# A change to a kernel

A Trainium2 kernel in raw Bass. Each change is traced through the code before it is run; then its result is given, and at the end why.

## The inputs

From the reference program:

~~~python
D_MODEL = 1024
BATCH = 1
SEQ = 512
DEPTH = 2
DEC_BATCH = 8
DEC_SEQ = 8
PAST_LEN = 4096
PAGE_SIZE = 128
N_MEM = 256
D_CONV = D_MODEL
CONV_W = 3
D_SG = D_MODEL
SG_GROUPS = 8
SG_GROUP_DIM = D_SG // SG_GROUPS
CHUNK = 128
X_HEADS = 4
X_HEAD_DIM = D_MODEL // X_HEADS
N_KEYS = 128
N_EXPERTS = N_KEYS * N_KEYS
PEER_HEADS = 8
PEER_TOPK = 16
PEER_QDIM = 256
PEER_HALF = PEER_QDIM // 2
PEER_BLOCK = 128
EPS = 1e-6
N_IN = 3 * D_CONV + 2 * D_SG + 2 * D_MODEL
SPLITS = (D_CONV, 2 * D_CONV, 3 * D_CONV, 3 * D_CONV + D_SG, 3 * D_CONV + 2 * D_SG,
          3 * D_CONV + 2 * D_SG + D_MODEL)
kernel_name = 'hybrid_conv_sgu_peer_decoder_step'
~~~

The reference program's inputs, by name, type and shape:

~~~text
x_prompt: float32 [1, 512, 1024]
x_sample: float32 [8, 8, 1024]
state_conv: float32 [2, 8, 2, 1024]
cache_mem_k: float32 [2, 8, 256, 4, 256]
cache_mem_v: float32 [2, 8, 256, 4, 256]
mem_prompt: float32 [1, 256, 1024]
g_mix: float32 [2, 1024]
w_in: float32 [2, 1024, 7168]
conv_w: float32 [2, 3, 1024]
w_a_out: float32 [2, 1024, 1024]
sg_ln_g: float32 [2, 1024]
sg_ln_b: float32 [2, 1024]
sg_w: float32 [2, 8, 128, 128]
sg_b: float32 [2, 8, 128]
w_b_out: float32 [2, 1024, 1024]
w_mix_o: float32 [2, 1024, 1024]
g_xattn: float32 [2, 1024]
g_mem: float32 [2, 1024]
w_xq: float32 [2, 1024, 1024]
w_xk: float32 [2, 1024, 1024]
w_xv: float32 [2, 1024, 1024]
w_xo: float32 [2, 1024, 1024]
g_ffn: float32 [2, 1024]
w_pq: float32 [2, 1024, 2048]
sub_keys: float32 [2, 8, 2, 128, 128]
peer_u: float32 [2, 16384, 1024]
peer_v: float32 [2, 16384, 1024]
g_final: float32 [1024]
~~~

## The kernel

This version passes the check below. Parts that the changes do not touch are left out, as marked.

~~~python
from contextlib import ExitStack
import concourse.bass as bass
from concourse import mybir
P = 128
DM = 1024
KC = DM // P
SEQ, NSEQ, NDEC = 512, 8, 8
NS = NSEQ * NDEC
GROUPS = [[(0, P), (1, P)], [(2, P), (3, P), (4, NS)]]
GC = 2 * P
NTILE = 5
DEPTH, CW = 2, 3
HEADS, HD, NMEM = 4, 256, 256
MC = NMEM // P
# ... lines 15 to 18 left out
UW = 512
SLOTS = 3
BLK = 4
UF = KC * UW
GRP = 4
NU, NV = 6, 6
WRING = 4
NDIAG = 6
TSLOT = 4
# ... lines 28 to 59 left out
    return sum(tile_picks(rows) for t, rows in GROUPS[p % 2])
# ... lines 61 to 77 left out
def pass_of_pick(m):
# ... lines 79 to 85 stand in the diff
        return last if i else 13.7 * n - last * (n - 1)
    def block(kind, a, owner):
        return [((kind, BLK * a + i), owner, 1, fm) for i in range(BLK)]
# ... lines 89 to 102 stand in the diff
        jobs += [(("zo",), "act", 2, 1)]
# ... lines 104 to 106 left out
    jobs += [(("mo", i), "dve", 2, tm(i, nt)) for i in range(nt)]
# ... lines 108 to 119 stand in the diff
    if g:
        jobs += [(("ss",), "act", 2, 5)]
    for c in range(KC):
        jobs += [(("o", c), "act", 1, 1)]
        if g and c == BESIDE:
            jobs += [(("pt", 2), "dve", 2, 2)]
# ... lines 126 to 132 stand in the diff
    for h in range(PH):
# ... lines 134 to 141 left out
def queries_before(h):
    if h == 0:
# ... lines 144 to 150 stand in the diff
        score = {("sc", h): (0, 0, 3, 8, 13, 18, 24, 29)[h] for h in range(PH)}
        at, out = 0, []
        for j in mine:
# ... lines 154 to 161 left out
    if carries(p):
        first, since = late, end - CLOSE
        for h in range(PH):
            after = [k for k, j in enumerate(mine) if j[0] == ("sc", h)][0] + 1
# ... lines 166 to 176 left out
def plan_jobs():
    jobs, index, bank, before, turn, ahead, starts = [], {}, {}, {}, {}, {}, {}
    spans = plan_sums()[1]
    held_by_sums = [(first + LAG, step)
# ... lines 181 to 187 stand in the diff
            name = (p, *name)
            index[name] = len(jobs)
            jobs.append((name, owner))
# ... lines 191 to 223 left out
def plan_units(index):
    units, last = [], []
    def add(p, kind, n, *job):
        units.append((p, kind, n))
        last.append(index[(p, *job)])
    def add_block(p, kind, a):
        add(p, kind, a, kind, BLK * a + BLK - 1)
    for p in range(2 * DEPTH):
        g = p % 2
        nt = len(GROUPS[g])
# ... lines 234 to 240 left out
                add_block(p, kind, a)
# ... lines 242 to 252 stand in the diff
            for b in range(0, NSEQ, 2):
                add(p, "vb", b // 2, "os", b + 1)
        for n in range(2):
            add(p, "xo", n, "xo", nt - 1)
        for a in range(PH // 2):
            add_block(p, "pq", a)
# ... lines 259 to 264 stand in the diff
def plan_sums():
    on_pe, spans = {}, []
    def span(first, after, step, keep=lambda m: True, bank=6):
# ... lines 268 to 280 left out
        for i, (t, rows) in enumerate(GROUPS[p % 2]):
# ... lines 282 to 287 left out
def decoder_step(nc, A, O):
    jobs, JOB, BANK, BEFORE, TURN, AHEAD, STARTS = plan_jobs()
# ... lines 290 to 296 left out
    dve_order = sorted(dve_turn)
# ... lines 298 to 304 stand in the diff
    with ExitStack() as ctx:
        def sb(name, shape, dt=F32):
            return ctx.enter_context(nc.sbuf_tensor(name, shape, dt))
        def sem(name):
            s = ctx.enter_context(nc.semaphore(name))
            sems.append(s)
            return s
        sems = []
        X = sb("X", [P, NTILE, DM])
# ... lines 314 to 319 left out
        urow = sb("urow", [P, NU, DM])
        vrow = sb("vrow", [P, NV, DM])
        KV = sb("KV", [P, 4 * DM])
        TMP = sb("TMP", [P, 1620])
        ident = sb("ident", [P, P])
        tri = sb("tri", [P, P])
# ... lines 326 to 328 left out
        eps = sb("eps", [P, 1])
# ... lines 330 to 335 left out
        std = sb("std", [P, 8])
        rstd = sb("rstd", [P, 8])
# ... lines 338 to 351 left out
        GV = sb("GV", [72, P])
# ... lines 353 to 366 left out
        SGB, LN_ROW, FFN_ROW = GV[0:KC, :], 32, 64
        mem = RB[:, 0:2 * DM].rearrange("p (m d) -> p m d", m=MC)
# ... lines 369 to 374 stand in the diff
        S = [RB[:, 0:2 * DM], KV[:, 0:2 * DM], RB[:, 2 * DM:3 * DM]]
        XN = RV[:, :].rearrange("p (t d) -> p t d", t=3)
        VT = XN
# ... lines 378 to 381 left out
        sgT = KV[:, 2 * DM:3 * DM].rearrange("p (g t) -> p g t", g=KC)
        sgT64 = KV[0:NS, 3 * DM:3 * DM + 8 * NS].rearrange("p (g t) -> p g t", g=KC)
        kT = KV[:, 0:2 * DM].rearrange("p (c n) -> p c n", c=KC)
        vmem = KV[:, 2 * DM:4 * DM].rearrange("p (m d) -> p m d", m=MC)
# ... lines 386 to 393 left out
        sgw = TMP[:, 0:DM].rearrange("p (g s) -> p g s", g=KC)
# ... lines 395 to 418 left out
        def streams_last(q):
            return peer_tiles[q][0] == 2 * DEPTH - 1
# ... lines 421 to 431 left out
        def pt(job, rows=P):
            return ps[0:rows, BANK[job]:BANK[job] + 2, :].rearrange("p a n -> p (a n)")
        def chunks(ap):
            return ap.rearrange("p (c n) -> p c n", c=KC)
# ... lines 436 to 438 left out
        dve_evac = sem("dve_evac")
        row_spent = sem("row_spent")
# ... lines 441 to 444 left out
        x_in = sem("x_in")
        x_rest = sem("x_rest")
        const_done = sem("const_done")
        par_in = sem("par_in")
        gat_in = sem("gat_in")
# ... lines 450 to 455 left out
        xn_done = sem("xn_done")
        ln_stat = sem("ln_stat")
        ln_std = sem("ln_std")
        vn_done = sem("vn_done")
        zl_done = sem("zl_done")
# ... lines 461 to 466 stand in the diff
        v_out = sem("v_out")
# ... lines 468 to 472 left out
        ffn_in = sem("ffn_in")
# ... lines 474 to 491 left out
        class Chain:
            def __init__(self, eng, s):
                self.eng, self.s, self.n = eng, s, 0
            def mark(self, ins):
                self.n += 1
                ins.then_inc(self.s, 1)
            def wait(self):
                self.eng.wait_ge(self.s, self.n)
            def link(self, ins):
                self.mark(ins)
                self.wait()
        def await_job(eng, name):
            eng.wait_ge(job_done, JOB[name] + 1)
        def await_evac(eng, name):
            eng.wait_ge({"act": act_evac, "dve": dve_evac, "row": row_spent}[owner[name]], TURN[name])
        def tiles_to(p, i):
            return sum(len(GROUPS[q % 2]) for q in range(p)) + i + 1
        def norms_to(p, n, i):
            return 3 * tiles_to(p, -1) + n * len(GROUPS[p % 2]) + i + 1
        def roots_to(p, n, part):
            return sum(len(norm_parts(q, k)) for q in range(p + 1) for k in range(3) if (q, k) < (p, n)) + part + 1
        def layer_of(p):
            return p // 2
# ... lines 515 to 526 left out
        def topk_steps(p, i, step):
            first, after = topk_window(p, i)
# ... lines 529 to 547 left out
        @block.sync
# ... lines 549 to 566 stand in the diff
                    sp.dma_start(state, A["state_conv"][l].rearrange("b j d -> (b j) d")).then_inc(st_in, 16)
                    for b in range(NSEQ):
                        sp.dma_start(sgw8[b * NDEC:(b + 1) * NDEC, :, :],
                                     A["sg_w"][l, :, 0:NDEC, 0:NDEC].rearrange("g t s -> t g s")).then_inc(sg8_in, 16)
                for i, g in enumerate(("sg_ln_g", "sg_ln_b")):
                    sp.dma_start(GV[LN_ROW + i * KC:LN_ROW + (i + 1) * KC, :], A[g][l].rearrange("(c p) -> c p", p=P)).then_inc(ln_in, 16)
                sp.dma_start(SGB, A["sg_b"][l]).then_inc(sgb_in, 16)
                sp.dma_start(GV[FFN_ROW:FFN_ROW + KC, :], A["g_ffn"][l].rearrange("(c p) -> c p", p=P)).then_inc(ffn_in, 16)
# ... lines 575 to 591 left out
            def store_memory(p, kind, src, name, s):
                l = layer_of(p)
                for m in range(MC):
                    await_evac(sp, (p, kind, m))
                    sp.dma_start(O[name][l, 0, m * P:(m + 1) * P].rearrange("p h e -> p (h e)"), src[:, m, :]).then_inc(s, 16)
                sp.wait_ge(s, 32 * (l + 1))
            def load_subkeys(p):
                sp.dma_start(skeys, A["sub_keys"][layer_of(p)].rearrange("h i n k -> n (h i) k")).then_inc(skeys_in, 16)
            asides = []
            for p in range(2 * DEPTH):
                if p:
                    asides.append((LAST_SC[p - 1], load_vectors, (p,)))
                if p % 2:
# ... lines 605 to 623 stand in the diff
                    while asides and JOB[asides[0][0]] < unit_last[i - SLOTS]:
                        job, aside, args = asides.pop(0)
                        await_job(sp, job)
                        aside(*args)
                    q, spent, part = units[i - SLOTS]
                    if spent in TOKEN_KINDS and part == 0:
                        sp.wait_ge(half_read, halves.index((q, spent)) + 1)
                    else:
                        sp.wait_ge(job_done, unit_last[i - SLOTS] + 1)
                if kind in ("kb", "vb"):
                    src = A["cache_mem_k" if kind == "kb" else "cache_mem_v"][layer_of(p), 2 * n:2 * n + 2]
                    src, dst = src.rearrange("b (m p) h e -> p (b m) (h e)", p=P), row_slot((p, kind, n))
                elif kind in TOKEN_KINDS:
                    name, part = cols[kind]
                    src = A[name][layer_of(p), n * 4 * P:(n + 1) * 4 * P, part * DM:(part + 1) * DM].rearrange("(k p) n -> p k n", p=P)
                    dst = row_slot((p, kind, n))
                else:
                    name, part = cols[kind]
                    c0 = part * DM + n * UW
                    src = A[name][layer_of(p), :, c0:c0 + UW].rearrange("(k p) n -> p k n", p=P)
                    dst = slot((p, kind, n))
# ... lines 645 to 649 left out
            for t in range(NTILE):
                sp.wait_ge(y_done, t + 1)
                dst = O["y_prompt"][0, t * P:(t + 1) * P, :] if t < 4 else O["y_sample"].rearrange("b l d -> (b l) d")
                src = final_place(t)
# ... lines 654 to 657 left out
        def _(pool):
# ... lines 659 to 675 left out
            tables = [A[name].rearrange("l n d -> (l n) d") for name in ("peer_u", "peer_v")]
            def gather(table, ring, slot, m):
                q, e = picks[m]
# ... lines 679 to 684 stand in the diff
                        pool.wait_ge(idx_done, turn_of_pick(m))
                    if m >= NU:
                        pool.wait_ge(u_read, m - NU + 1)
                    gather(tables[0], urow, m % NU, m).then_inc(u_in[m % NU], 16)
                if m >= LAG:
# ... lines 690 to 692 left out
                    gather(tables[1], vrow, v % NV, v).then_inc(v_in[v % NV], 16)
        @block.tensor
        def _(pe):
# ... lines 696 to 710 left out
            def peer_to(n):
                while summed[0] < len(on_pe_picks):
                    m = on_pe_picks[summed[0]]
                    if sum_step(m) >= n:
                        return
                    k = on_pe[m]
                    bank = spans[k][2]
                    if m in pe_first:
                        earlier = [j for j in range(k) if spans[j][2] == bank]
                        if earlier:
                            pe.wait_ge(merged, earlier[-1] + 1)
                        for b in (bank, bank + 1):
                            if b in holder:
                                await_evac(pe, holder.pop(b))
                    pe.wait_ge(diag_done, pe_turn[m] + 1)
                    pe.wait_ge(v_in[m % NV], 16 * (m // NV + 1))
                    for b in range(2):
                        o = pe.matmul(ps[:, bank + b, :], diag[:, pe_turn[m] % NDIAG, :],
                                      vrow[:, m % NV, b * 512:(b + 1) * 512],
                                      start=m in pe_first, stop=m in pe_last)
                    o.then_inc(v_on_pe, 1)
                    summed[0] += 1
# ... lines 733 to 735 left out
            def transposes(name, ins, rows_in, cols, step=P):
                begin(name)
                for i, a in enumerate(ins):
                    m = pe.transpose(ps[0:cols, BANK[name] + i * step // 512, i * step % 512:i * step % 512 + rows_in],
                                     a, ident[0:rows_in, 0:rows_in])
                end(m)
# ... lines 742 to 750 left out
            def project_tokens(p, kind, src, tiles):
                for i, rows in enumerate(tiles):
                    begin((p, kind, i))
                first, after = STARTS[p, kind, 0], AHEAD[p, kind, 0]
                whole = KC * (len(tiles) + 1) // 2
                past = 0
# ... lines 757 to 762 stand in the diff
                            past += 1
                            for a in range(2):
                                m = pe.matmul(ps[0:rows, BANK[p, kind, i] + a, :], src[:, k, i * P:i * P + rows],
                                              row_slot((p, kind, n))[:, k % 4, a * 512:(a + 1) * 512],
                                              start=(k == 0), stop=(k == KC - 1))
                        if not n and i + 1 == len(tiles):
                            m.then_inc(half_read, 1)
                        if n and i + 1 < len(tiles):
                            m.then_inc(job_done, 1)
                end(m)
            def spread(name, row, rows, first):
                begin(name)
                for c in range(KC):
                    at = row + first + c
                    m = pe.matmul(pt(name)[:, c * P:(c + 1) * P], ident[row:row + rows, at:at + 1].to_broadcast([rows, P]),
                                  GV[row:row + rows, :], start=True, stop=True)
                end(m)
            def trunk(p):
# ... lines 781 to 783 left out
                nt = len(tiles)
                def norm_transposes(n, first=0, after=nt):
                    for i in range(first, after):
                        rows = tiles[i][1]
# ... lines 788 to 812 stand in the diff
                if g:
                    pe.wait_ge(zl_done, KC * (l + 1))
                    transposes((p, "zo"), [zl[:, c, :] for c in range(KC)], P, 2 + 2 * NSEQ)
                pe.wait_ge(vn_done, tiles_to(p, nt - 1))
                pe.wait_ge(sgb_in, 16 * (p + 1))
                for c in range(KC):
# ... lines 819 to 827 stand in the diff
                        m = pe.matmul(out[:, GC:GC + NS], VT[0:NS, 2, c * P:(c + 1) * P], sgT64[:, c, :], start=False, stop=True)
                    end(m)
                made_by = {"oa": (p, "b", KC - 1), "ob": (p, "mx", KC - 1)}
                for a in range(2):
                    for kind, src in (("ga", hT), ("oa", F1), ("gb", hT), ("ob", F2)):
                        if a == 0 and kind in made_by:
                            await_evac(pe, made_by[kind])
                        for c in range(BLK * a, BLK * a + BLK):
                            project((p, kind, c), c, src)
                await_evac(pe, (p, "ob", KC - 1))
# ... lines 838 to 840 left out
                else:
                    pe.wait_ge(mem_norm, l + 1)
# ... lines 843 to 853 stand in the diff
                def prompt_scores(i):
                    begin((p, "s", i))
                    out = pt((p, "s", i))
                    for h in range(HEADS):
                        await_evac(pe, (p, "q", 2 * h + 1))
# ... lines 859 to 869 left out
                def sample_scores(b):
                    for m in range(MC):
                        await_evac(pe, (p, "kb", b, m))
# ... lines 873 to 877 left out
                                             start=(b == 0 and e == 0 and h % 2 == 0), stop=(b == NSEQ - 1 and e == 1 and h % 2 == 1))
# ... lines 879 to 884 stand in the diff
                if g:
                    key_transposes(1)
                prob_transposes(1, P)
                if g:
                    for b in BEFORE[p, "ss"]:
                        await_evac(pe, b)
# ... lines 891 to 909 left out
                if g:
                    out = pt((p, "os", 0), NS)
                    for b in range(NSEQ):
# ... lines 913 to 915 left out
                        for h in range(HEADS):
                            for m in range(MC):
                                last = pe.matmul(out[:, h * HD:(h + 1) * HD], pS[b][:, 2 * h + m, :],
                                                 cached(p, "vb", b)[:, m, h * HD:(h + 1) * HD],
                                                 start=(b == 0 and m == 0 and h % 2 == 0),
                                                 stop=(b == NSEQ - 1 and m == MC - 1 and h % 2 == 1))
                        end(last)
                    await_evac(pe, (p, "os", NSEQ - 1))
# ... lines 924 to 931 stand in the diff
                for i in range(2):
                    transposes((p, "sk", i), [skeys[:, 8 * i + j, :] for j in range(8)], P, P)
                norm_transposes(2, nt - 1)
                for h in range(PH):
# ... lines 936 to 938 left out
                    await_evac(pe, (p, "pq", 2 * h + 1))
# ... lines 940 to 951 left out
        def _(act):
            ch = Chain(act, act_chain)
            mine, seen, groups, diagonals = owned("act"), [], [0], [0]
# ... lines 955 to 987 left out
            def peer_to(n):
                while asides and asides[0][0] <= n:
                    step, aside, args = asides.pop(0)
                    groups_to(step)
                    aside(*args)
                groups_to(n)
# ... lines 994 to 1012 left out
            def diagonals_to(n):
                while diagonals[0] < len(on_pe_picks) and sum_step(on_pe_picks[diagonals[0]]) - DIAG_EARLY < n:
# ... lines 1015 to 1018 left out
                    act.activation(diag[:, pe_turn[m] % NDIAG, :], ident[:, :], ACT.Copy,
                                   scale=wts[:, m // GRP % WRING, m % GRP:m % GRP + 1]).then_inc(diag_done, 1)
# ... lines 1021 to 1027 left out
            def take(name):
                assert mine[len(seen)] == name, (mine[len(seen)], name)
                seen.append(name)
                finished(name)
            def evac(name, out, in_, func=ACT.Copy):
                take(name)
                act.activation(out, in_, func).then_inc(act_evac, 1)
            def trunk(p):
# ... lines 1036 to 1038 left out
                nt = len(tiles)
                def squares(n):
# ... lines 1041 to 1046 stand in the diff
                                finished((p, "mo", nt - 1))
# ... lines 1048 to 1054 left out
                        act.activation(std[:, first:after], ssq[:, first:after], ACT.Sqrt, bias=eps[:, :], scale=1.0 / DM).then_inc(sq_done, 1)
# ... lines 1056 to 1089 left out
                if not g:
                    emptied((p, "ob", KC - 1))
                    act.wait_ge(mem_in, 16 * (l + 1))
                    for m in range(MC):
                        ch.mark(act.activation(RB[:, (2 + m) * DM:(3 + m) * DM], mem[:, m, :], ACT.Square,
                                               accum_out=ssq[:, 5 + m:6 + m]))
# ... lines 1096 to 1111 stand in the diff
                def exps(i, rows, name):
                    take(name)
                    act.wait_ge(max_done, tiles_to(p, i))
# ... lines 1115 to 1124 left out
                def evac_keys(b):
                    for m in range(MC):
# ... lines 1127 to 1132 stand in the diff
                if g:
# ... lines 1134 to 1168 left out
            for p in range(2 * DEPTH):
# ... lines 1170 to 1179 stand in the diff
            ch = Chain(dve, dve_chain)
            mine, seen, steps = owned("dve"), [], [0]
            def finish(q):
                t, rows = peer_tiles[q][2:]
# ... lines 1184 to 1190 stand in the diff
                first, after, bank, step = spans[k]
                q = picks[after - 1][0]
# ... lines 1193 to 1197 left out
                dve.tensor_tensor(X[:, t, :], X[:, t, :], ps[:, bank:bank + 2, :].rearrange("p a n -> p (a n)"),
                                  ALU.add).then_inc(merged, 1)
# ... lines 1200 to 1232 left out
            def peer_to(n):
                while steps[0] < n:
                    m = steps[0]
                    if m < len(picks):
                        dot(m)
                    if m >= LAG and m - LAG not in on_pe:
                        sum_up(m - LAG)
                    steps[0] += 1
                    for k, (first, after, bank, step) in enumerate(spans):
                        if step == steps[0]:
                            merge(k)
                    aside_to(steps[0])
                    for t in range(NTILE - 1):
                        if steps[0] == final_steps(t)[1]:
                            final_tile(t)
# ... lines 1248 to 1271 left out
            def take(name):
                assert mine[len(seen)] == name, (mine[len(seen)], name)
                seen.append(name)
                peer_to(AHEAD[name])
                await_job(dve, name)
            def done(ins):
                ins.then_inc(dve_evac, 1)
# ... lines 1279 to 1310 left out
            def expert_ids(marks, h, nh, out, l):
# ... lines 1312 to 1314 left out
                ins = dve.scalar_tensor_tensor(out=whole, in0=keys[:, :, 0, :], scalar=float(NK), in1=keys[:, :, 1, :],
# ... lines 1316 to 1424 left out
            def trunk(p):
# ... lines 1426 to 1428 left out
                nt = len(tiles)
# ... lines 1430 to 1432 left out
                def scale(k, part):
                    first, after = norm_parts(p, k)[part]
                    dve.wait_ge(sq_done, roots_to(p, k, part))
                    ch.link(dve.reciprocal(rstd[:, first:after], std[:, first:after]))
                    for i in range(first, after):
# ... lines 1438 to 1444 stand in the diff
                        ins.then_inc(xn_done, 1)
                def evac_norm(k, i):
                    rows = tiles[i][1]
                    take((p, "n", k, i))
                    src = chunks(pt((p, "n", k, i)))[:, :, 0:rows]
                    dst = hT[:, :, i * P:i * P + rows]
                    done(dve.tensor_tensor(dst, src, gain(k).unsqueeze(2).to_broadcast([P, KC, rows]), ALU.mult))
                def add_to_x(kind, i):
                    t, rows = tiles[i]
# ... lines 1454 to 1468 stand in the diff
                                           tri64[:, :].unsqueeze(1).to_broadcast([NS, KC, NS]), ALU.mult))
# ... lines 1470 to 1475 stand in the diff
                        ch.mark(dve.bn_stats(bns[0:rows, i, j, :], VT[0:rows, i, j * 512:(j + 1) * 512]))
                    ch.wait()
# ... lines 1478 to 1492 stand in the diff
                def short_conv(c):
# ... lines 1494 to 1500 left out
                    ins = dve.tensor_tensor(z[:, 2:NZ], hp[:, 0:GC], f[:, 0:GC], ALU.mult)
                    if g:
# ... lines 1503 to 1505 left out
                        ins = dve.tensor_tensor(zs[:, :, 2:10], hp[:, GC:NM].rearrange("p (b n) -> p b n", b=NSEQ),
# ... lines 1507 to 1528 left out
                for a in range(2):
                    for c in range(BLK * a, BLK * a + BLK):
                        short_conv(c)
                    for c in range(BLK * a, BLK * a + BLK):
                        take((p, "b", c))
                        done(dve.tensor_tensor(F1[:, c, 0:n], pf((p, "b", c)), F1[:, c, 0:n], ALU.mult))
                emptied((p, "b", KC - 1))
# ... lines 1536 to 1541 stand in the diff
                for a in range(2):
# ... lines 1543 to 1557 left out
                if not g:
                    dve.wait_ge(mem_std, l + 1)
                    ch.link(dve.reciprocal(rstd[:, 5:7], std[:, 5:7]))
                    for m in range(MC):
                        ins = dve.tensor_scalar(mem[:, m, :], mem[:, m, :], rstd[:, 5 + m:6 + m], None, ALU.mult)
# ... lines 1563 to 1569 stand in the diff
                    if g and i == 1:
                        scale(1, 1)
                    evac_norm(1, i)
                def maxima(i, rows, name):
                    peer_to(AHEAD[name])
                    await_job(dve, name)
                    ch.link(dve.tensor_reduce(rmax[0:rows, i, :], pt(name, rows).rearrange("p (h m) -> p h m", h=HEADS), AX, ALU.max))
                    dve.tensor_scalar(nmax[0:rows, i, :], rmax[0:rows, i, :], -1.0 / 16.0, None, ALU.mult).then_inc(max_done, 1)
# ... lines 1578 to 1595 left out
                if g:
# ... lines 1597 to 1599 left out
                    await_job(dve, (p, "pt", 1))
# ... lines 1601 to 1604 left out
                    for b in range(NSEQ):
                        ins = dve.tensor_tensor(pS[b], chunks(pt((p, "pt", 2)))[:, :, 0:NS], only(b), ALU.mult)
# ... lines 1607 to 1621 stand in the diff
            ch.mark(dve.memset(eps[:, :], EPS))
            ch.mark(dve.memset(ssq[:, :], 1.0))
# ... lines 1624 to 1628 left out
            dve.sem_inc(const_done, 1)
# ... lines 1630 to 1644 left out
def kernel(**inputs):
# ... lines 1646 to 1651 left out
    for name in _INS:
        a = _np.ascontiguousarray(inputs[name])
        arrays[f"in_{name}_dram"] = a
        ins[name] = nc.dram_tensor(f"in_{name}_dram", a.shape, _mybir.dt.from_np(a.dtype), kind="ExternalInput").ap()
# ... lines 1656 to 1660 left out
~~~

## The check

Each version is built for the chip and then run in the instruction-level simulator with its race detector on. The run must end, and the outputs must be finite and agree with the reference within bounds. A version can fail by a data race, a semaphore race, a deadlock, NaN or inf, wrong values, a read of memory that it has not written, or a refusal by the build. The simulator fills memory that was never written with NaN and refuses most reads of bytes that still belong to an earlier tile.

## Change 1, to the kernel above

~~~diff
--- before.py
+++ after.py
@@ -79,7 +79,8 @@
     return max(p for p in range(2 * DEPTH) if pick_base(p) <= m)
 def groups_by_step(at):
     return min(at, STEPS_IN_ALL - LAG) // GRP
-def phase_jobs(g):
+def phase_jobs(p):
+    g = p % 2
     nt = len(GROUPS[g])
     fm, last = 8 * ncols(g) * 4 / 2290, 7.1
     def tm(i, n):
@@ -89,14 +90,17 @@
     jobs = [(("par",), "act", 1, 0.2)]
     if g:
         jobs += [(("st",), "act", 1, 1)]
-    jobs += [(("sw",), "dve", 2, 1)]
+    if p:
+        jobs += [(("sw",), "dve", 2, 1)]
     if g:
         jobs += [(("sw64",), "dve", 1, 1)]
     jobs += [(("n", 0, i), "dve", 2, 2 if i else 14) for i in range(nt)]
     jobs += [(("v", i), "act", 2, tm(i, nt)) for i in range(nt)]
+    if not p:
+        jobs += [(("sw",), "dve", 2, 1)]
     for a in range(2):
         jobs += block("c", a, "act")
-        if a == 0:
+        if a == 0 and p:
             jobs += [(("lg",), "dve", 2, 1), (("lb",), "dve", 2, 2 * nt)]
         jobs += block("h", a, "dve") + block("b", a, "dve") + block("u", a, "act")
     if g:
@@ -108,12 +112,16 @@
     if not g:
         jobs += [(("mt", m), "dve", 2, 1) for m in range(MC)]
         jobs += [(("k", m), "act", 2, tm(m, MC)) for m in range(MC)]
-        jobs += [(("vv", m), "act", 2, tm(m, MC)) for m in range(MC)]
+    values = [(("vv", m), "act", 2, tm(m, MC)) for m in range(MC)]
+    if not g and p:
+        jobs += values
     jobs += [(("kt", m), "act", 2, 1) for m in range(MC)]
     jobs += [(("n", 1, i), "dve", 2, 2 if i or g else 14) for i in range(nt)]
     jobs += [(("q", c), "act", 1, fm) for c in range(KC)]
     keys = [[(("kb", b, m), "act", 2, 2.6) for m in range(MC)] if g else [] for b in range(NSEQ)]
     jobs += [(("s", 0), "act", 2, 4), (("s", 1), "act", 2, 4)]
+    if not p:
+        jobs += values
     jobs += keys[0] + [(("pt", 0), "act", 2, 2)] + keys[1] + [(("pt", 1), "act", 2, 2)]
     for b in range(2, NSEQ):
         jobs += keys[b]
@@ -126,7 +134,8 @@
     if g:
         jobs += [(("os", b), "act" if b == NSEQ - 1 else "none", 2, 3.5) for b in range(NSEQ)]
         jobs += [(("ot",), "act", 1, 3)]
-    jobs += [(("fg",), "row", 2, 2)]
+    if p:
+        jobs += [(("fg",), "row", 2, 2)]
     jobs += [(("xo", i), "dve", 2, tm(i, nt)) for i in range(nt)]
     norms = [(("n", 2, i), "act", 2, 2) for i in range(nt)]
     jobs += norms[:-1] + [(("sk", 0), "act", 2, 2), (("sk", 1), "act", 2, 2)] + norms[-1:]
@@ -144,7 +153,7 @@
         return (0, 1)
     return tuple(range(2 if h == 1 else 2 * h + 2, min(2 * h + 4, 2 * PH)))
 def places(p):
-    mine = phase_jobs(p % 2)
+    mine = phase_jobs(p)
     late = [k for k, j in enumerate(mine) if j[0] == ("pq", 0)][0]
     early = [k for k, j in enumerate(mine) if j[0] == ("c", 0)][0]
     if p == 0:
@@ -181,7 +190,7 @@
                     for first, after, at, step in spans]
     user, counts, cursor = {}, {"act": 0, "dve": 0, "row": 0, "none": 0}, 0
     for p in range(2 * DEPTH):
-        mine = phase_jobs(p % 2)
+        mine = phase_jobs(p)
         place = places(p)
         names = [j[0] for j in mine]
         for k, (name, owner, width, cost) in enumerate(mine):
@@ -242,11 +251,14 @@
         for n in range(2):
             add(p, "mo", n, "mo", nt - 1)
         if not g:
-            for kind in ("k", "vv"):
+            for kind in ("k", "vv") if p else ("k",):
                 for n in range(2):
                     add(p, kind, n, kind, MC - 1)
         for a in range(2):
             add_block(p, "q", a)
+        if not p:
+            for n in range(2):
+                add(p, "vv", n, "vv", MC - 1)
         if g:
             for b in range(0, NSEQ, 2):
                 add(p, "kb", b // 2, "kb", b + 1, MC - 1)
@@ -259,6 +271,8 @@
     return units, last
 def norm_parts(p, n):
     nt = len(GROUPS[p % 2])
+    if p == 0 and n == 0:
+        return [(i, i + 1) for i in range(nt)]
     return [(0, nt)] if n == 0 or n == 1 and p % 2 == 0 else [(0, nt - 1), (nt - 1, nt)]
 def plan_peer():
     return [(p, i, t, rows) for p in range(2 * DEPTH) for i, (t, rows) in enumerate(GROUPS[p % 2])]
@@ -298,7 +312,7 @@
     pe_first = {min(m for m in on_pe if on_pe[m] == i): i for i in range(len(spans))}
     pe_last = {max(m for m in on_pe if on_pe[m] == i): i for i in range(len(spans))}
     tile_last = {m: q for m, (q, k) in enumerate(picks) if k == tile_picks(peer_tiles[q][3]) - 1}
-    width = {name: j[2] for p in range(2 * DEPTH) for name, j in (((p, *j[0]), j) for j in phase_jobs(p % 2))}
+    width = {name: j[2] for p in range(2 * DEPTH) for name, j in (((p, *j[0]), j) for j in phase_jobs(p))}
     units, unit_last = plan_units(JOB)
     UNIT = {u: i for i, u in enumerate(units)}
     owner = dict(jobs)
@@ -369,6 +383,9 @@
         memT = RB[:, 2 * DM:4 * DM].rearrange("p (c n) -> p c n", c=KC)
         ktok = RB[:, 0:2 * DM].rearrange("p (m d) -> p m d", m=MC)
         qT, oT = F1, F2
+        first_memT = urow[:, 0:2, :].rearrange("p s d -> p (s d)").rearrange("p (c n) -> p c n", c=KC)
+        first_ktok = urow[:, 2:4, :]
+        first_lg, first_lb, first_fg, first_bias = [vrow[:, i, :] for i in range(4)]
         spent = m16[:, :, :].rearrange("p (h i) n -> p h i n", i=2)
         sel = spent[:, :, 1, :]
         part_of = m16[:, :, :].bitcast(U16).rearrange("p (h i) n -> p h i n", i=2)[:, :, 0, :].rearrange("p h (j n) -> p h j n", j=2)
@@ -461,6 +478,8 @@
         zlo_out = sem("zlo_out")
         vn_out = sem("vn_out")
         mem_in = sem("mem_in")
+        spread_in = sem("spread_in")
+        x_second = sem("x_second")
         mem_std = sem("mem_std")
         mem_norm = sem("mem_norm")
         k_out = sem("k_out")
@@ -549,18 +568,27 @@
         def _(sp):
             def load_x(t):
                 x = A["x_prompt"][0, t * P:(t + 2) * P, :].rearrange("(t p) d -> p t d", p=P)
-                sp.dma_start(X[:, t:t + 2, :], x).then_inc(x_rest if t else x_in, 16)
+                sp.dma_start(X[:, t:t + 2, :], x).then_inc(x_rest, 16)
+            def load_first():
+                for t in range(2):
+                    sp.dma_start(X[:, t, :], A["x_prompt"][0, t * P:(t + 1) * P, :]).then_inc(x_second if t else x_in, 16)
+            def load_spread():
+                for dst, src in ((first_lg, A["sg_ln_g"][0]), (first_lb, A["sg_ln_b"][0]),
+                                 (first_bias, A["sg_b"][0].rearrange("g t -> (g t)")), (first_fg, A["g_ffn"][0])):
+                    sp.dma_start(dst, src.partition_broadcast(P)).then_inc(spread_in, 16)
             def load_sample():
                 sp.dma_start(X[0:NS, 4, :], A["x_sample"].rearrange("b l d -> (b l) d")).then_inc(x_rest, 16)
             def load_vectors(p):
                 load_early(p)
+                load_gating(p)
                 load_late(p)
             def load_early(p):
                 l = layer_of(p)
                 for i, g in enumerate(("g_mix", "g_xattn", "g_mem")):
                     sp.dma_start(PAR[i * KC:(i + 1) * KC, :], A[g][l].rearrange("(c p) -> c p", p=P)).then_inc(par_in, 16)
                 sp.dma_start(PAR[3 * KC:6 * KC, :], A["conv_w"][l].rearrange("j (c p) -> (j c) p", p=P)).then_inc(par_in, 16)
-                sp.dma_start(sgw, A["sg_w"][l].rearrange("g t s -> t g s")).then_inc(gat_in, 16)
+            def load_gating(p):
+                sp.dma_start(sgw, A["sg_w"][layer_of(p)].rearrange("g t s -> t g s")).then_inc(gat_in, 16)
             def load_late(p):
                 l = layer_of(p)
                 if p % 2:
@@ -605,19 +633,24 @@
                     asides.append(((p, "zo"), store_values, (p,)))
                 asides.append(((p, "ob", KC - 1), load_memory, (p,)))
                 if not p % 2:
-                    asides.append(((p, "k", MC - 1), store_memory, (p, "k", ktok, "new_mem_k_p", k_out)))
+                    asides.append(((p, "k", MC - 1), store_memory, (p, "k", ktok if p else first_ktok, "new_mem_k_p", k_out)))
+                if not p % 2 and p:
                     asides.append(((p, "vv", MC - 1), store_memory, (p, "vv", vmem, "new_mem_v_p", v_out)))
                 asides.append(((p, "ss") if p % 2 else (p, "s", 1), load_subkeys, (p,)))
+                if not p:
+                    asides.append(((p, "vv", MC - 1), store_memory, (p, "vv", vmem, "new_mem_v_p", v_out)))
             cols = {"c": ("w_in", 1), "h": ("w_in", 2), "b": ("w_in", 0), "u": ("w_in", 3), "v": ("w_in", 4),
                     "ga": ("w_in", 5), "gb": ("w_in", 6), "oa": ("w_a_out", 0), "ob": ("w_b_out", 0),
                     "mo": ("w_mix_o", 0), "k": ("w_xk", 0), "vv": ("w_xv", 0), "q": ("w_xq", 0),
                     "xo": ("w_xo", 0), "pq": ("w_pq", 0)}
             halves = [(q, spent) for q, spent, part in units if spent in TOKEN_KINDS and part == 0]
-            load_x(0)
+            load_first()
             load_early(0)
             for i, (p, kind, n) in enumerate(units):
                 if i == 2:
+                    load_gating(0)
                     load_late(0)
+                    load_spread()
                     load_x(2)
                     load_sample()
                 if i >= SLOTS:
@@ -679,6 +712,7 @@
                 return pool.indirect_dma_start(
                     ring[:, slot, :], None, table,
                     bass.IndirectOffsetOnAxis(ap=idx[:, q % TSLOT, e:e + 1], axis=0))
+            pool.wait_ge(k_out, 32)
             for m in range(STEPS_IN_ALL):
                 if m < len(picks):
                     if m == 0 or turn_of_pick(m) > turn_of_pick(m - 1):
@@ -757,6 +791,8 @@
                 for n in range(2):
                     await_unit((p, kind, n))
                     for i, rows in enumerate(tiles):
+                        if kind == "v" and not n:
+                            await_evac(pe, (p, "n", 0, i))
                         for k in range(4 * n, 4 * n + 4):
                             if past < whole:
                                 peer_to(first + (after - first) * past // whole)
@@ -788,25 +824,30 @@
                         pe.wait_ge(xn_done, norms_to(p, n, i))
                         src = norm_rows(p, n, i)
                         transposes((p, "n", n, i), [src[0:rows, c * P:(c + 1) * P] for c in range(KC)], rows, P)
-                    if after == nt:
+                    if n and after == nt:
                         await_evac(pe, (p, "n", n, nt - 1))
                 pe.wait_ge(par_in, 64 * (p + 1))
                 transposes((p, "par"), [PAR[:, :]], 6 * KC, P)
                 if g:
                     pe.wait_ge(st_in, 16 * (l + 1))
                     transposes((p, "st"), [state[:, c * P:(c + 1) * P] for c in range(KC)], 2 * NSEQ, P, 2 * NSEQ)
-                pe.wait_ge(gat_in, 16 * (p + 1))
-                transposes((p, "sw"), [sgw[:, c, :] for c in range(KC)], P, P)
+                def gating_transposes():
+                    pe.wait_ge(gat_in, 16 * (p + 1))
+                    transposes((p, "sw"), [sgw[:, c, :] for c in range(KC)], P, P)
+                if p:
+                    gating_transposes()
                 if g:
                     pe.wait_ge(sg8_rep, l + 1)
                     transposes((p, "sw64"), [sgw64[:, c, :] for c in range(KC)], NS, NS, NS)
                 norm_transposes(0)
                 project_tokens(p, "v", hT, [rows for t, rows in tiles])
+                if not p:
+                    gating_transposes()
                 for a in range(2):
                     for kind in "chbu":
                         for c in range(BLK * a, BLK * a + BLK):
                             project((p, kind, c), c, hT)
-                        if kind == "c" and a == 0:
+                        if kind == "c" and a == 0 and p:
                             pe.wait_ge(ln_in, 32 * (p + 1))
                             spread((p, "lg"), LN_ROW, 2 * KC, 0)
                             spread((p, "lb"), LN_ROW, 2 * KC, KC)
@@ -819,9 +860,10 @@
                     begin((p, "mx", c))
                     out = pf((p, "mx", c))
                     pick_row = ident[0:KC, c:c + 1].to_broadcast([KC, P])
-                    pe.matmul(out[:, 0:GC], pick_row, SGB.unsqueeze(1).to_broadcast([KC, 2, P]), start=True, stop=False)
+                    if p:
+                        pe.matmul(out[:, 0:GC], pick_row, SGB.unsqueeze(1).to_broadcast([KC, 2, P]), start=True, stop=False)
                     for i in range(2):
-                        m = pe.matmul(out[:, i * P:(i + 1) * P], VT[:, i, c * P:(c + 1) * P], sgT[:, c, :], start=False, stop=(i == 1))
+                        m = pe.matmul(out[:, i * P:(i + 1) * P], VT[:, i, c * P:(c + 1) * P], sgT[:, c, :], start=not p, stop=(i == 1 or not p))
                     if g:
                         pe.matmul(out[:, GC:GC + NS], pick_row, SGB[:, 0:NDEC].unsqueeze(1).to_broadcast([KC, NSEQ, NDEC]),
                                   start=True, stop=False)
@@ -843,11 +885,11 @@
                     for m in range(MC):
                         transposes((p, "mt", m), [mem[:, m, c * P:(c + 1) * P] for c in range(KC)], P, P)
                     await_evac(pe, (p, "mt", MC - 1))
-                    for kind in ("k", "vv"):
-                        project_tokens(p, kind, memT, [P] * MC)
+                    for kind in ("k", "vv") if p else ("k",):
+                        project_tokens(p, kind, memT if p else first_memT, [P] * MC)
                     await_evac(pe, (p, "k", MC - 1))
                 for m in range(MC):
-                    transposes((p, "kt", m), [ktok[:, m, c * P:(c + 1) * P] for c in range(KC)], P, P)
+                    transposes((p, "kt", m), [(ktok if p else first_ktok)[:, m, c * P:(c + 1) * P] for c in range(KC)], P, P)
                 norm_transposes(1)
                 for c in range(KC):
                     project((p, "q", c), c, hT)
@@ -879,6 +921,8 @@
                     return last
                 prompt_scores(0)
                 prompt_scores(1)
+                if not p:
+                    project_tokens(p, "vv", first_memT, [P] * MC)
                 if g:
                     key_transposes(0)
                 prob_transposes(0, P)
@@ -924,8 +968,9 @@
                     transposes((p, "ot"), [probs[0][0:NS, c * P:(c + 1) * P] for c in range(KC)], NS, P, NS)
                     await_evac(pe, (p, "ot"))
                 await_evac(pe, (p, "o", KC - 1))
-                pe.wait_ge(ffn_in, 16 * (p + 1))
-                spread((p, "fg"), FFN_ROW, KC, 0)
+                if p:
+                    pe.wait_ge(ffn_in, 16 * (p + 1))
+                    spread((p, "fg"), FFN_ROW, KC, 0)
                 project_tokens(p, "xo", oT, [rows for t, rows in tiles])
                 norm_transposes(2, 0, nt - 1)
                 pe.wait_ge(skeys_in, 16 * (p + 1))
@@ -1041,6 +1086,8 @@
                     for first, after in norm_parts(p, n):
                         for i in range(first, after):
                             t, rows = tiles[i]
+                            if n == 0 and p == 0:
+                                act.wait_ge(x_second if i else x_in, 16)
                             if n == 0 and l:
                                 act.wait_ge(x_final, tiles_to(p - 2, i))
                             if n == 1 and not g:
@@ -1096,16 +1143,19 @@
                     ch.wait()
                     act.activation(std[:, 5:7], ssq[:, 5:7], ACT.Sqrt, bias=eps[:, :], scale=1.0 / DM).then_inc(mem_std, 1)
                 squares(1)
+                def evac_values():
+                    for m in range(MC):
+                        evac((p, "vv", m), vmem[:, m, :], pt((p, "vv", m)))
                 if not g:
                     for m in range(MC):
-                        evac((p, "k", m), ktok[:, m, :], pt((p, "k", m)))
-                    for m in range(MC):
-                        evac((p, "vv", m), vmem[:, m, :], pt((p, "vv", m)))
+                        evac((p, "k", m), (ktok if p else first_ktok)[:, m, :], pt((p, "k", m)))
+                    if p:
+                        evac_values()
                 if p:
                     act.wait_ge(idx_done, turns_to(p - 1, 1))
                 for m in range(MC):
                     evac((p, "kt", m), kT[:, :, m * P:(m + 1) * P], chunks(pt((p, "kt", m))))
-                if not g:
+                if not g and p:
                     act.wait_ge(k_out, 32 * (l + 1))
                 for c in range(KC):
                     evac((p, "q", c), qT[:, c, 0:n], pf((p, "q", c)))
@@ -1127,6 +1177,8 @@
                         evac((p, "kb", b, m), kbT[b % 2][:, :, m * P:(m + 1) * P], chunks(pt((p, "kb", b, m))))
                 exps(0, P, (p, "s", 0))
                 exps(1, P, (p, "s", 1))
+                if not p:
+                    evac_values()
                 if g:
                     evac_keys(0)
                 evac_probs(0)
@@ -1170,10 +1222,10 @@
                 if not p:
                     act.wait_ge(const_done, 2)
                     act.activation(std[:, 7:8], eps[:, :], ACT.Sqrt)
-                    act.wait_ge(x_in, 16)
                 trunk(p)
             assert len(seen) == len(mine)
             peer_to(STEPS_IN_ALL)
+            act.activation(std[:, 7:8], eps[:, :], ACT.Sqrt)
             final_square(NTILE - 1)
         @block.vector
         def _(dve):
@@ -1184,7 +1236,8 @@
                 if rows < P:
                     half = normed(q)[0:rows, :]
                     ch.link(dve.tensor_copy(half, X[rows:P, t, :]))
-                    ch.mark(dve.memset(X[rows:P, t, :], 0.0))
+                    if not streams_last(q):
+                        ch.mark(dve.memset(X[rows:P, t, :], 0.0))
                     ch.link(dve.tensor_tensor(X[0:rows, t, :], X[0:rows, t, :], half, ALU.add))
                 dve.sem_inc(x_final, 1)
             def merge(k):
@@ -1438,7 +1491,7 @@
                         t, rows = tiles[i]
                         if k == 2:
                             ins = dve.scalar_tensor_tensor(out=norm_rows(p, k, i)[0:rows, :], in0=X[0:rows, t, :],
-                                                           scalar=rstd[0:rows, i:i + 1], in1=pt((p, "fg"), rows),
+                                                           scalar=rstd[0:rows, i:i + 1], in1=pt((p, "fg"), rows) if p else first_fg,
                                                            op0=ALU.mult, op1=ALU.mult)
                         else:
                             ins = dve.tensor_scalar(norm_rows(p, k, i)[0:rows, :], X[0:rows, t, :], rstd[0:rows, i:i + 1], None, ALU.mult)
@@ -1454,15 +1507,19 @@
                     take((p, kind, i))
                     done(dve.tensor_tensor(X[0:rows, t, :], X[0:rows, t, :], pt((p, kind, i), rows), ALU.add))
                 peer_to(AHEAD[p, "par"])
-                scale(0, 0)
+                for part in range(len(norm_parts(p, 0))):
+                    scale(0, part)
                 if g:
                     dve.wait_ge(sg8_in, 16 * NSEQ * (l + 1))
                     s64 = sgw64.rearrange("p g (b s) -> p g b s", b=NSEQ)
                     for c in range(KC):
                         rep = dve.tensor_copy(s64[:, c], sgw8[:, c, :].unsqueeze(1).to_broadcast([NS, NSEQ, NDEC]))
                     rep.then_inc(sg8_rep, 1)
-                take((p, "sw"))
-                done(dve.tensor_tensor(sgT, chunks(pt((p, "sw"))), tri[:, :].unsqueeze(1).to_broadcast([P, KC, P]), ALU.mult))
+                def evac_gating():
+                    take((p, "sw"))
+                    done(dve.tensor_tensor(sgT, chunks(pt((p, "sw"))), tri[:, :].unsqueeze(1).to_broadcast([P, KC, P]), ALU.mult))
+                if p:
+                    evac_gating()
                 if g:
                     take((p, "sw64"))
                     done(dve.tensor_tensor(sgT64, chunks(ps[0:NS, BANK[p, "sw64"], :]),
@@ -1470,6 +1527,8 @@
                 emptied((p, "par"))
                 for i in range(nt):
                     evac_norm(0, i)
+                if not p:
+                    evac_gating()
                 for i, (t, rows) in enumerate(tiles):
                     emptied((p, "v", i))
                     for j in range(2):
@@ -1478,15 +1537,19 @@
                     dve.bn_aggr(bna[0:rows, i, :], bns[0:rows, i, :, :]).then_inc(ln_stat, 1)
                 dve.wait_ge(ln_std, p + 1)
                 ch.link(dve.reciprocal(rstd[:, 0:nt], std[:, 0:nt]))
-                take((p, "lg"))
-                take((p, "lb"))
+                if p:
+                    take((p, "lg"))
+                    take((p, "lb"))
+                else:
+                    dve.wait_ge(spread_in, 64)
                 for i, (t, rows) in enumerate(tiles):
                     v = VT[0:rows, i, :]
                     ch.link(dve.tensor_scalar(v, v, bna[0:rows, i, 0:1], rstd[0:rows, i:i + 1], ALU.subtract, ALU.mult))
-                    ch.link(dve.tensor_tensor(v, v, pt((p, "lg"), rows), ALU.mult))
-                    dve.tensor_tensor(v, v, pt((p, "lb"), rows), ALU.add).then_inc(vn_done, 1)
-                dve.wait_ge(vn_done, tiles_to(p, nt - 1))
-                dve.sem_inc(dve_evac, 2)
+                    ch.link(dve.tensor_tensor(v, v, pt((p, "lg"), rows) if p else first_lg, ALU.mult))
+                    dve.tensor_tensor(v, v, pt((p, "lb"), rows) if p else first_lb, ALU.add).then_inc(vn_done, 1)
+                if p:
+                    dve.wait_ge(vn_done, tiles_to(p, nt - 1))
+                    dve.sem_inc(dve_evac, 2)
                 if not g:
                     ch.mark(dve.memset(z[:, 0:CW - 1], 0.0))
                 ts = tmp[:, GC:NM].rearrange("p (b n) -> p b n", b=NSEQ)
@@ -1536,6 +1599,9 @@
                 for c in range(KC):
                     take((p, "mx", c))
                     out = pf((p, "mx", c))
+                    if not p:
+                        pair_of = out[:, 0:GC].rearrange("p (i t) -> p i t", i=2)
+                        ch.link(dve.tensor_tensor(pair_of, pair_of, first_bias[:, c * P:(c + 1) * P].unsqueeze(1).to_broadcast([P, 2, P]), ALU.add))
                     emptied((p, "u", c))
                     done(dve.tensor_tensor(F2[:, c, 0:n], F2[:, c, 0:n], out[:, 0:n], ALU.mult))
                     emptied((p, "mx", c))
@@ -1563,7 +1629,7 @@
                     ins.then_inc(mem_norm, 1)
                     for m in range(MC):
                         take((p, "mt", m))
-                        done(dve.tensor_tensor(memT[:, :, m * P:(m + 1) * P], chunks(pt((p, "mt", m))),
+                        done(dve.tensor_tensor((memT if p else first_memT)[:, :, m * P:(m + 1) * P], chunks(pt((p, "mt", m))),
                                                gain(2).unsqueeze(2).to_broadcast([P, KC, P]), ALU.mult))
                     scale(1, 0)
                 for i in range(nt):
@@ -1607,15 +1673,17 @@
                         ins.then_inc(ps_done, 1)
                     dve.wait_ge(ps_done, NSEQ * (l + 1))
                     dve.sem_inc(dve_evac, 1)
-                peer_to(AHEAD[p, "fg"])
-                await_job(dve, (p, "fg"))
+                if p:
+                    peer_to(AHEAD[p, "fg"])
+                    await_job(dve, (p, "fg"))
                 for i in range(nt):
                     if i == nt - 1:
                         scale(2, 0)
                     add_to_x("xo", i)
                 scale(2, 1)
-                dve.wait_ge(xn_done, norms_to(p, 2, nt - 1))
-                dve.sem_inc(row_spent, 1)
+                if p:
+                    dve.wait_ge(xn_done, norms_to(p, 2, nt - 1))
+                    dve.sem_inc(row_spent, 1)
                 for k in range(len(head_groups(p))):
                     top_group(p, k)
                 weigh_group(p, len(head_groups(p)) - 1)
~~~

### Trace

1. Hunks in order.
- `phase_jobs(p)`: in pass 0 `sw` moves after `v`, `vv` moves after `s`, and `lg`, `lb`, `fg` vanish. This touches bank plans and TURN counts.
- `places`, `plan_jobs`, `width`: pass p in place of p % 2.
- `plan_units`: pass 0 `vv` units follow the `q` units.
- `norm_parts(0, 0)`: [(0,1),(1,2)].
- Views: `first_memT` is urow 0:2, `first_ktok` is urow 2:4, and `first_lg/lb/fg/bias` are vrow 0..3. New semaphores are `spread_in` and `x_second`.
- Sync: X tiles 0 and 1 load apart, `sgw` loads later, four broadcast loads are added, and the asides are reordered.
- Pool: waits for `k_out` 32.
- PE: `v` waits per norm tile; `sw` and `vv` move; pass 0 drops the spreads, the `ln_in` and `ffn_in` waits, and the bias matmul.
- ACT: X waits per tile, `vv` evacuation moves, the `k_out` wait is dropped in pass 0, and a late Sqrt is added.
- DVE: scales by parts, moves `sw`, reads the vrow vectors, adds the bias in PSUM, and skips some increments and the last memset.

2. Job order in pass 0. The jobs run par, n0, n1, v0, v1, sw, c, and so on. PE issues `norm_transposes(0)`, `project_tokens(p, "v", ...)`, then `gating_transposes()`. DVE takes n0 and n1, then `evac_gating()`. The orders agree. Later jobs are s0, s1, vv0, vv1, pt0. PE runs both scores, then `vv`, then `prob_transposes(0, P)`. ACT runs both exps, then `evac_values()`, then `evac_probs(0)`. These also agree.

3. Counts. Does dropping `lg`, `lb` and `fg` upset a TURN? The counts come from `phase_jobs(p)`. `dve.sem_inc(dve_evac, 2)` and `dve.sem_inc(row_spent, 1)` are both under `if p:`. Pass 1's `fg` therefore has row turn 1 and meets the first increment. This closes.

4. Units and asides. Pass 0 loads run q blocks, vv 0, vv 1, xo. The PE order is the same, so `half_read` indices follow it. The asides wait on ob, k, s1, vv1, which is increasing JOB order, and then on LAST_SC[0]. `store_memory` waits for `v_out` 32 before pass 1 vectors load. No cycle appears: `vv` weights can load before the `vv` store is reached, because an aside runs only when its job is below `unit_last[i - SLOTS]`.

5. Norm of pass 0. ACT waits `x_in` for i=0 and `x_second` for i=1, one 16 each. `roots_to(0,0,0)` is 1 and `roots_to(0,0,1)` is 2. DVE loops over both parts. The printed lines do not show the Square scratch; the verdict does not use it. For i = 0 and 1, PE waits `await_evac(pe, (p, "n", 0, i))` before the hT columns of tile i are read; both waits precede the c block.

6. urow overlap. DVE writes `first_memT`, and PE waits `await_evac(pe, (p, "mt", MC - 1))` before reading it. ACT writes `first_ktok`; PE waits on k, and the store waits on each k evacuation. Can gathers hit these bytes early? Pool waits `k_out` 32, which is two stores of 16. The sync wait inside `store_memory` keeps layer 1 increments later. `idx_done` comes from pass 0 top-k, after PE has issued pq, which follows vv. The last PE read of `first_memT` is thus ahead of the first gather.

7. vrow overlap. Four loads add 16 each, and DVE waits `spread_in` 64, the whole total. `first_bias` and `first_fg` are read later on DVE. The first gather into vrow needs `idx_done`, raised after `scale(2, 1)`. Shapes are [128, 1024] in all four, and `sg_b` flattens 8 x 128. This closes.

8. Bias in PSUM. In pass 0 both 128-column matmuls have start and stop true. The second start clears bits over the bank, not data (the Trainium skill, "PSUM — Partial Sum Buffer"), and neither half accumulates. The DVE add has one PSUM input and one SBUF input and an fp32 output, which is legal. `ch.link` precedes the multiply that reads it. Column block c broadcast down the partitions equals the former picked row c.

9. `sgT` visibility. DVE writes it in `evac_gating()` and afterwards increments `vn_done` behind several linked waits. PE waits `vn_done` before `mx`. This closes.

10. Waits removed with the spreads. `load_late(0)` still issues, with no pass condition, `sp.dma_start(GV[LN_ROW + i * KC:...]...).then_inc(ln_in, 16)` and `sp.dma_start(GV[FFN_ROW:...]...).then_inc(ffn_in, 16)`. Formerly `pe.wait_ge(ln_in, 32)` and `pe.wait_ge(ffn_in, 16)` in pass 0 proved that these writes had landed before PE reached LAST_SC[0]. Sync awaited that job and then rewrote the rows. Both PE waits are now under `p`. Which other wait covers the landing?

11. Following the rewrite. The aside `(LAST_SC[0], load_vectors, (1,))` calls `load_early(1)`, `load_gating(1)` and `load_late(1)`, writing GV rows 32..47 and 64..71 a second time. Waits met before that include `par_in` 64, `gat_in` 16, `sgb_in` 16, `spread_in` 64, the X semaphores and job counts. None counts the first `ln_in` or `ffn_in` loads. `sgb_in` belongs to another DMA. The printed loader bodies hold no wait between the writes; lines 575 to 591 are left out, and no order is assumed from them.

12. Does sharing the sync queue order them? The Trainium skill, "DMA: Bandwidth & Descriptors", says that two DMAs through one engine or queue are not ordered in their writes, and that only the full completion semaphore shows the data landed. The first load of GV[32:40] and the second are two writes of the same SBUF bytes with no wait on the first. Both load layer 0 values in passes 0 and 1, so the values agree; the accesses still conflict. Pass 1 waits `ln_in` 64, after both, which orders the read but not the pair.

13. `SGB` and PAR. `sgb_in` 16 and `par_in` 64 are still waited in pass 0, so those rows do not share the fault. The count 64 for `ln_in` is the sum of all four increments, so no early release arises.

14. Tail. The extra Sqrt writes std column 7 from eps, initialised at the start. Skipping the memset for the last streamed tile leaves rows 64..127 of X tile 4, which only a later pass would consume; the final square's row range is left out.

15. Weighing. Orders, counts and new buffers close. What remains is the double write of the LN and FFN rows of GV, unordered once the pass 0 waits are gone. The values are equal, so the race detector rather than the comparison would report it. The forecast is a data race; the doubt is whether the detector takes same-queue DMA writes as ordered.

Verdict before the run: it fails with a data race (chance of passing: 36 in 100).

### Result

The version passed the check. It also gave the right result on a Trainium2 chip.

## Why change 1 passed

A near version failed with a semaphore race:

~~~text
SemaphoreRace: Activation (I-17845) waits for semaphore $111 x_in >= 16, which can be met by SP (I-52) (incremented it to 16) and also by SP (I-53) (incremented it to 32): on hardware the wait may pass after either.
~~~

From that version to this one:

~~~diff
--- before.py
+++ after.py
@@ -480,4 +480,5 @@
         mem_in = sem("mem_in")
         spread_in = sem("spread_in")
+        x_second = sem("x_second")
         mem_std = sem("mem_std")
         mem_norm = sem("mem_norm")
@@ -571,5 +572,5 @@
             def load_first():
                 for t in range(2):
-                    sp.dma_start(X[:, t, :], A["x_prompt"][0, t * P:(t + 1) * P, :]).then_inc(x_in, 16)
+                    sp.dma_start(X[:, t, :], A["x_prompt"][0, t * P:(t + 1) * P, :]).then_inc(x_second if t else x_in, 16)
             def load_spread():
                 for dst, src in ((first_lg, A["sg_ln_g"][0]), (first_lb, A["sg_ln_b"][0]),
@@ -1087,5 +1088,5 @@
                             t, rows = tiles[i]
                             if n == 0 and p == 0:
-                                act.wait_ge(x_in, 16 * (i + 1))
+                                act.wait_ge(x_second if i else x_in, 16)
                             if n == 0 and l:
                                 act.wait_ge(x_final, tiles_to(p - 2, i))
~~~

The sharpest break point is the split load of the first two X tiles. Pass 0 now normalises each tile as it arrives, because `norm_parts` returns `(i, i + 1)` parts. ACT must know that tile 0 itself has landed, while both loads may be in flight.

In the near version both loads incremented `x_in`, and ACT used `act.wait_ge(x_in, 16 * (i + 1))`. The message says that ACT I-17845's wait for 16 could be met by SP I-52 or by SP I-53. The first tile could then be read before its load finished.

The Trainium skill, "DMA: Bandwidth & Descriptors", states the same rule: loads in flight that share a semaphore can fill each other's count, so a load that is waited for alone needs its own. The deciding line is `.then_inc(x_second if t else x_in, 16)`, matched by `act.wait_ge(x_second if i else x_in, 16)`. Each semaphore has one increment of 16 and a wait for all of it. The passing kernel before the change used one load on `x_in`, so it had no such ambiguity.

Other shared counts are safe because the wait takes the full sum of the increments issued up to then: `spread_in` 64 for four loads and `k_out` 32 for two stores. The `urow` and `vrow` views are last used before the first gathers that overwrite them.

The trace in hindsight. Steps 12 and 15 went wrong. From the missing pass 0 waits on `ln_in` and `ffn_in` they concluded that the detector would report two writes of the same GV rows. The skill supports the caution: one queue does not order the landing of two writes. That the checker treats this pair as a race was assumed. The run reported none, and it does not show whether the checker orders the pair or another wait does.

The printed code did show that the pair is mild: `layer_of(0)` and `layer_of(1)` are both 0, so both writes carry the same bytes, no pass 0 instruction reads them through `spread`, and pass 1 waits for the full `ln_in` 64. Step 12 noted the equal values, and that the accesses still conflict. The passing version still has this pair; one correct chip run does not prove its order.

Step 5 recorded one 16 on each X semaphore but did not say that a shared one would be a semaphore race, so the riskiest split closed without its reason.

To carry over. When one DMA is split so that a consumer can start on the first part, check that each part in flight has its own semaphore, or that the wait takes the full sum of all increments that are ordered neither after it nor after the ones it counts. When a wait is removed, separate a missing order that a reader depends on from a repeated write of equal bytes that nobody reads in between: equal values keep the second from the comparison, not from the race detector.
